# Building the PEER gate one-hot operands with group-wide broadcast instructions instead of per-token ones

A Trainium2 kernel in raw Bass, reviewed for correctness before it was run.

## The reference

~~~python
import jax, jax.numpy as jnp
from jax import lax
import numpy as np
D_MODEL = 1024
BATCH = 1
SEQ = 256
DEPTH = 2
CHUNK = 64
N_MIXERS = 2
N_ATTN_LAYERS = (DEPTH + 1) // 2
N_REC_LAYERS = DEPTH // 2
ATTN_HEADS = 16
HEAD_DIM = D_MODEL // ATTN_HEADS
LEFT_CHUNKS = 8
BAND = (LEFT_CHUNKS + 1) * CHUNK
REL_CLIP = 256
N_REL = 2 * REL_CLIP + 1
NEG_INF = -1e30
LRU_WIDTH = D_MODEL
LRU_HEADS = 4
LRU_BLOCK = LRU_WIDTH // LRU_HEADS
CONV_WIDTH = 4
LRU_C = 8.0
PEER_HEADS = 8
N_KEYS = 128
N_EXPERTS = N_KEYS * N_KEYS
PEER_TOPK = 16
D_KEY = 256
D_HALF = D_KEY // 2
PEER_TOKEN_BLOCK = 128
EPS = 1e-6
kernel_name = "hybrid_chunkattn_rglru_peer"
def rms_norm(x, g):
    xf = x.astype(jnp.float32)
    y = xf * lax.rsqrt(jnp.mean(xf * xf, axis=-1, keepdims=True) + EPS)
    return (y * g.astype(jnp.float32)).astype(x.dtype)
def rel_bias(table):
    i = jnp.arange(CHUNK)[:, None]
    j = jnp.arange(BAND)[None, :]
    dist = LEFT_CHUNKS * CHUNK + i - j
    idx = jnp.clip(dist, -REL_CLIP, REL_CLIP) + REL_CLIP
    return table[:, idx]
def chunk_attention(x, w_qkv, q_g, k_g, bias_table, w_out):
    b, s, _ = x.shape
    n_chunks = s // CHUNK
    q, k, v = jnp.split(x @ w_qkv, 3, axis=-1)
    q = rms_norm(q.reshape(b, s, ATTN_HEADS, HEAD_DIM), q_g)
    k = rms_norm(k.reshape(b, s, ATTN_HEADS, HEAD_DIM), k_g)
    v = v.reshape(b, s, ATTN_HEADS, HEAD_DIM)
    pad = ((0, 0), (LEFT_CHUNKS * CHUNK, 0), (0, 0), (0, 0))
    k_pad = jnp.pad(k, pad)
    v_pad = jnp.pad(v, pad)
    bias = rel_bias(bias_table).astype(jnp.float32)
    scale = HEAD_DIM ** -0.5
    key_off = jnp.arange(BAND)
    def one_chunk(c):
        start = c * CHUNK
        q_c = lax.dynamic_slice_in_dim(q, start, CHUNK, axis=1)
        k_c = lax.dynamic_slice_in_dim(k_pad, start, BAND, axis=1)
        v_c = lax.dynamic_slice_in_dim(v_pad, start, BAND, axis=1)
        scores = jnp.einsum('bqhd,bkhd->bhqk', q_c, k_c,
                            preferred_element_type=jnp.float32) * scale + bias
        valid = (key_off + start) >= LEFT_CHUNKS * CHUNK
        scores = jnp.where(valid, scores, NEG_INF)
        p = jax.nn.softmax(scores, axis=-1).astype(v.dtype)
        return jnp.einsum('bhqk,bkhd->bqhd', p, v_c)
    out = lax.map(one_chunk, jnp.arange(n_chunks))
    out = jnp.moveaxis(out, 0, 1).reshape(b, s, D_MODEL)
    return out @ w_out
def rglru_mixer(x, w_in, conv_w, conv_b, w_a, b_a, w_x, b_x, lam, w_out):
    b, s, _ = x.shape
    gate, u = jnp.split(x @ w_in, 2, axis=-1)
    u = lax.conv_general_dilated(
        u, conv_w[:, None, :], window_strides=(1,), padding=[(CONV_WIDTH - 1, 0)],
        dimension_numbers=('NWC', 'WIO', 'NWC'), feature_group_count=LRU_WIDTH) + conv_b
    uh = u.reshape(b, s, LRU_HEADS, LRU_BLOCK)
    r = jax.nn.sigmoid(jnp.einsum('bshi,hij->bshj', uh, w_a).reshape(b, s, LRU_WIDTH) + b_a)
    i = jax.nn.sigmoid(jnp.einsum('bshi,hij->bshj', uh, w_x).reshape(b, s, LRU_WIDTH) + b_x)
    log_a = -LRU_C * r.astype(jnp.float32) * jax.nn.softplus(-lam.astype(jnp.float32))
    a = jnp.exp(log_a)
    mult = jnp.sqrt(-jnp.expm1(2.0 * log_a))
    bx = mult * (i * u).astype(jnp.float32)
    def combine(left, right):
        a_l, b_l = left
        a_r, b_r = right
        return a_l * a_r, a_r * b_l + b_r
    _, h = lax.associative_scan(combine, (a, bx), axis=1)
    y = jax.nn.gelu(gate) * h.astype(x.dtype)
    return y @ w_out
def peer_ffn(h, w_q, sub_keys, u_tab, v_tab):
    b, s, d = h.shape
    t = b * s
    blocks = h.reshape(t // PEER_TOKEN_BLOCK, PEER_TOKEN_BLOCK, d)
    def one_block(xb):
        tb = xb.shape[0]
        q = (xb @ w_q).reshape(tb, PEER_HEADS, 2, D_HALF)
        s_half = jnp.einsum('thpc,pnc->thpn', q, sub_keys,
                            preferred_element_type=jnp.float32)
        top_s, top_i = lax.top_k(s_half, PEER_TOPK)
        cand = (top_s[:, :, 0, :, None] + top_s[:, :, 1, None, :]).reshape(
            tb, PEER_HEADS, PEER_TOPK * PEER_TOPK)
        best_s, best_c = lax.top_k(cand, PEER_TOPK)
        i1 = jnp.take_along_axis(top_i[:, :, 0], best_c // PEER_TOPK, axis=-1)
        i2 = jnp.take_along_axis(top_i[:, :, 1], best_c % PEER_TOPK, axis=-1)
        expert = i1 * N_KEYS + i2
        g = jax.nn.softmax(best_s, axis=-1)
        u_e = u_tab[expert]
        v_e = v_tab[expert]
        act = jax.nn.gelu(jnp.einsum('td,thkd->thk', xb, u_e,
                                     preferred_element_type=jnp.float32))
        return jnp.einsum('thk,thkd->td', (g * act).astype(xb.dtype), v_e)
    return lax.map(one_block, blocks).reshape(b, s, d)
def setup_inputs(seed: int = 0) -> dict:
    key = jax.random.key(seed)
    ks = jax.random.split(key, 24)
    f32 = jnp.float32
    NA, NR, W = N_ATTN_LAYERS, N_REC_LAYERS, LRU_WIDTH
    nrm = lambda k, shp, sc: jax.random.normal(k, shp, f32) * sc
    x = jax.random.normal(ks[0], (BATCH, SEQ, D_MODEL), f32)
    attn_norm_g = 1.0 + nrm(ks[1], (NA, D_MODEL), 0.05)
    attn_w_qkv = nrm(ks[2], (NA, D_MODEL, 3 * D_MODEL), D_MODEL ** -0.5)
    attn_q_g = 1.0 + nrm(ks[3], (NA, HEAD_DIM), 0.05)
    attn_k_g = 1.0 + nrm(ks[4], (NA, HEAD_DIM), 0.05)
    attn_rel_bias = nrm(ks[5], (NA, ATTN_HEADS, N_REL), 0.2)
    attn_w_out = nrm(ks[6], (NA, D_MODEL, D_MODEL), D_MODEL ** -0.5)
    rec_norm_g = 1.0 + nrm(ks[7], (NR, D_MODEL), 0.05)
    rec_w_in = nrm(ks[8], (NR, D_MODEL, 2 * W), D_MODEL ** -0.5)
    rec_conv_w = nrm(ks[9], (NR, CONV_WIDTH, W), CONV_WIDTH ** -0.5)
    rec_conv_b = nrm(ks[10], (NR, W), 0.02)
    rec_w_a = nrm(ks[11], (NR, LRU_HEADS, LRU_BLOCK, LRU_BLOCK), LRU_BLOCK ** -0.5)
    rec_b_a = nrm(ks[12], (NR, W), 0.02)
    rec_w_x = nrm(ks[13], (NR, LRU_HEADS, LRU_BLOCK, LRU_BLOCK), LRU_BLOCK ** -0.5)
    rec_b_x = nrm(ks[14], (NR, W), 0.02)
    a0 = jax.random.uniform(ks[15], (NR, W), f32, minval=0.9, maxval=0.999)
    base = a0 ** (1.0 / LRU_C)
    rec_lambda = jnp.log(base) - jnp.log1p(-base)
    rec_w_out = nrm(ks[16], (NR, W, D_MODEL), W ** -0.5)
    ffn_norm_g = 1.0 + nrm(ks[17], (DEPTH, D_MODEL), 0.05)
    peer_w_q = nrm(ks[18], (DEPTH, D_MODEL, PEER_HEADS * D_KEY), D_MODEL ** -0.5)
    peer_sub_keys = nrm(ks[19], (DEPTH, 2, N_KEYS, D_HALF), D_HALF ** -0.5)
    peer_u = nrm(ks[20], (DEPTH, N_EXPERTS, D_MODEL), D_MODEL ** -0.5)
    peer_v = nrm(ks[21], (DEPTH, N_EXPERTS, D_MODEL), D_MODEL ** -0.5)
    return {"x": x, "attn_norm_g": attn_norm_g, "attn_w_qkv": attn_w_qkv,
            "attn_q_g": attn_q_g, "attn_k_g": attn_k_g, "attn_rel_bias": attn_rel_bias,
            "attn_w_out": attn_w_out, "rec_norm_g": rec_norm_g, "rec_w_in": rec_w_in,
            "rec_conv_w": rec_conv_w, "rec_conv_b": rec_conv_b, "rec_w_a": rec_w_a,
            "rec_b_a": rec_b_a, "rec_w_x": rec_w_x, "rec_b_x": rec_b_x,
            "rec_lambda": rec_lambda, "rec_w_out": rec_w_out, "ffn_norm_g": ffn_norm_g,
            "peer_w_q": peer_w_q, "peer_sub_keys": peer_sub_keys,
            "peer_u": peer_u, "peer_v": peer_v}
def reference(x, attn_norm_g, attn_w_qkv, attn_q_g, attn_k_g, attn_rel_bias, attn_w_out,
              rec_norm_g, rec_w_in, rec_conv_w, rec_conv_b, rec_w_a, rec_b_a, rec_w_x,
              rec_b_x, rec_lambda, rec_w_out, ffn_norm_g, peer_w_q, peer_sub_keys,
              peer_u, peer_v):
    for layer in range(DEPTH):
        j = layer // N_MIXERS
        if layer % N_MIXERS == 0:
            x = x + chunk_attention(rms_norm(x, attn_norm_g[j]), attn_w_qkv[j], attn_q_g[j],
                                    attn_k_g[j], attn_rel_bias[j], attn_w_out[j])
        else:
            x = x + rglru_mixer(rms_norm(x, rec_norm_g[j]), rec_w_in[j], rec_conv_w[j],
                                rec_conv_b[j], rec_w_a[j], rec_b_a[j], rec_w_x[j], rec_b_x[j],
                                rec_lambda[j], rec_w_out[j])
        x = x + peer_ffn(rms_norm(x, ffn_norm_g[layer]), peer_w_q[layer], peer_sub_keys[layer],
                         peer_u[layer], peer_v[layer])
    return x
_drawn_inputs = setup_inputs
def setup_inputs(seed=0):
    import zlib
    import numpy as np
    out = dict(_drawn_inputs(seed))
    spreads = {}
    factors = {'attn_norm_g': 3.328,
     'attn_q_g': 6.174,
     'attn_k_g': 7.699,
     'rec_b_a': 26.443,
     'rec_b_x': 8.0,
     'ffn_norm_g': 8.0,
     'peer_w_q': 2.696,
     'peer_sub_keys': 2.686,
     'peer_u': 2.985,
     'peer_v': 2.701}
    for name, (base, spread) in spreads.items():
        noise = np.random.default_rng([zlib.crc32(name.encode()), seed]).standard_normal(out[name].shape)
        drawn = base * np.exp(spread * noise) if base else spread * noise
        out[name] = __import__('jax').numpy.asarray(drawn.astype(out[name].dtype))
    for name, factor in factors.items():
        out[name] = (out[name] * factor).astype(out[name].dtype)
    return out
~~~

## The kernel before

This version passed the check below.

Parts that the change does not touch are left out, as marked.

~~~python
from contextlib import ExitStack
import concourse.bass as bass
from concourse import mybir
F32 = mybir.dt.float32
F32R = mybir.dt.float32r
U32 = mybir.dt.uint32
ALU = mybir.AluOpType
ACT = mybir.ActivationFunctionType
AX = mybir.AxisListType.X
P = 128
SEQ = 256
D = 1024
TB = SEQ // P
KC = D // P
BANK = 512
EPS = 1e-6
HEADS = 16
HD = D // HEADS
CHUNK = 64
NEG = -1e30
PHEADS = 8
TOPK = 16
NKEYS = 128
RAW_SLOTS = 4
HI_SLOTS = 4
LO_SLOTS = 2
UNROLL = 4
TILES = NKEYS
HALF = TILES // 2
BODIES = HALF // UNROLL
GROUP = 4
GROUPS = SEQ // GROUP
W_SLOTS = 4
GATE_BANKS = 2
EXP_AT = 12
TURN_AT = 14
LRU_HEADS = 4
CONV = 4
LRU_C = 8.0
LOG1P_TERMS = 9
QKV_TILES, PROJ_TILES, UP_TILES = 3 * KC, KC, 2 * KC
AT_QKV = 0
AT_WOUT = AT_QKV + QKV_TILES
AT_WQ = [AT_WOUT + PROJ_TILES, 0]
AT_U = [AT_WQ[0] + UP_TILES, 0]
AT_WIN = AT_U[0] + 2 * TILES
AT_RWOUT = AT_WIN + UP_TILES
AT_WQ[1] = AT_RWOUT + PROJ_TILES
AT_U[1] = AT_WQ[1] + UP_TILES
STREAM = AT_U[1] + 2 * TILES
TURN = {"norm0": 0, "attn": 1, "norm1": 2, "norm2": 3, "norm3": 4}
SPLIT = {"norm0": 0, "attn": 1, "norm1": 2, "norm2": 3, "rec": 4, "norm3": 5}
ACT_COLS = NKEYS * SEQ
X_NORM = 30720
A_BIAS, A_S, A_P, A_PT, A_O = 0, 4096, 6144, 8192, 10240
A_QT, A_KT, A_SQ, A_QKV = 12288, 14336, 16384, 24576
P_QT, P_TOP, P_S, P_KEYS, P_HIT, P_HALF, P_TOPF, P_SLOT = 16384, 17408, 19456, 23552, 23808, 25856, 26368, 26624
R_R, R_A, R_TH, R_WA, R_GATE, R_UPAD, R_UC = 0, 4096, 6144, 8192, 16384, 18432, 20544
UPAD = SEQ + CONV
class Count:
    def __init__(self, sem):
        self.sem, self.n = sem, 0
    def up(self, ins):
        ins.then_inc(self.sem, 1)
        self.n += 1
        return self.n
def trunk(nc, x_in, norm_g, w_qkv, qk_g, rel_rows, w_out, w_in, rec_p, w_ax, rec_w_out, w_q,
          keys_t, u_t, v_t, out):
    ctx = ExitStack()
    with ctx:
        def sb(name, shape, dt=F32):
            return ctx.enter_context(nc.sbuf_tensor(name, shape, dt))
        def sem(name):
            return ctx.enter_context(nc.semaphore(name))
        big = sb("big", [P, ACT_COLS])
        x = sb("x", [P, TB, D])
        h_hi = sb("h_hi", [P, KC, SEQ], F32R)
        h_lo = sb("h_lo", [P, KC, SEQ], F32R)
        raw = sb("raw", [P, RAW_SLOTS, D])
        t_hi = sb("t_hi", [P, HI_SLOTS, D], F32R)
        t_lo = sb("t_lo", [P, LO_SLOTS, D], F32R)
        slotT = sb("slotT", [P, 3, SEQ])
        slot_hi = sb("slot_hi", [P, SEQ], F32R)
        hot1 = sb("hot1", [P, 2, GROUP, NKEYS], F32R)
        hot2 = sb("hot2", [P, 2, GROUP, 2, HALF], F32R)
        iota = sb("iota", [P, NKEYS])
        ident = sb("ident", [P, P])
        gains = sb("gains", [P, 4, KC])
        qkg = sb("qkg", [P, 2])
        recp = sb("recp", [P, KC, 8])
        stat = sb("stat", [P, 8])
        qstat = sb("qstat", [P, TB, 32])
        smax = sb("smax", [P, 2, 4])
        ssum = sb("ssum", [P, 2, 4])
        sinv = sb("sinv", [P, 4])
        gsum = sb("gsum", [P, 16])
        sp = sb("sp", [P, 4, KC])
        decay = sb("decay", [P, 2, KC])
        eps = sb("eps", [P, 1])
        ps = [ctx.enter_context(nc.psum_tensor(f"ps{i}", [P, BANK], F32)) for i in range(8)]
        def cols(a, n):
            return big[:, a:a + n]
        acts = big[:, :].rearrange("p (j t) -> p j t", t=SEQ)
        xn = cols(X_NORM, TB * D).rearrange("p (b d) -> p b d", b=TB)
        bias = cols(A_BIAS, 4096).rearrange("p (h j) -> p h j", h=HEADS)
        S = cols(A_S, 2048).rearrange("p (s h j) -> p s h j", s=2, h=4)
        Pr = cols(A_P, 2048).rearrange("p (s h j) -> p s h j", s=2, h=4)
        PT = cols(A_PT, 2048).rearrange("p (s b q) -> p s b q", s=2, b=8)
        O = cols(A_O, 2048).rearrange("p (b d) -> p b d", b=TB)
        QT = cols(A_QT, 2048).rearrange("p (c t) -> p c t", c=KC)
        KT = cols(A_KT, 2048).rearrange("p (c t) -> p c t", c=KC)
        qkv = cols(A_QKV, 6144).rearrange("p (b m) -> p b m", b=TB)
        qT = cols(P_QT, 1024).rearrange("p (s k t) -> p s k t", s=2, k=2)
        s_sb = cols(P_S, 4096).rearrange("p (h b k n) -> p h b k n", h=PHEADS, b=TB, k=2)
        keys = cols(P_KEYS, 2 * NKEYS).rearrange("p (k n) -> p k n", k=2)
        topv = cols(P_TOP, 512).rearrange("p (b h k j) -> p b h k j", b=TB, h=PHEADS, k=2)
        topi = cols(P_TOP + 512, 512).bitcast(U32).rearrange("p (b h k j) -> p b h k j", b=TB, h=PHEADS, k=2)
        bestv = cols(P_TOP + 1024, 256).rearrange("p (b h j) -> p b h j", b=TB, h=PHEADS)
        besti = cols(P_TOP + 1280, 256).bitcast(U32).rearrange("p (b h j) -> p b h j", b=TB, h=PHEADS)
        cand = cols(P_TOP + 1536, 512).rearrange("p (b c) -> p b c", b=TB)
        hit = cols(P_HIT, 2048).rearrange("p (k j) -> p k j", j=TOPK)
        half_u = cols(P_HALF, 256).bitcast(U32).rearrange("p (k m) -> p k m", k=2)
        half_f = cols(P_HALF + 256, 256).rearrange("p (k m) -> p k m", k=2)
        topf = cols(P_TOPF, 256).rearrange("p (h k j) -> p h k j", h=PHEADS, k=2)
        slot = cols(P_SLOT, 768).rearrange("p (w b m) -> p w b m", w=3, b=TB)
        w_hi = h_hi[:, 0:W_SLOTS, :]
        w_lo = h_lo[:, 0:W_SLOTS, :]
        gate = cols(R_GATE, 2048).rearrange("p (c t) -> p c t", c=KC)
        upad = cols(R_UPAD, KC * UPAD).rearrange("p (c t) -> p c t", c=KC)
        uc = cols(R_UC, 2048).rearrange("p (c t) -> p c t", c=KC)
        wax = cols(R_WA, 4096).rearrange("p (g h c m) -> p g h c m", g=2, h=LRU_HEADS, c=2)
        rg = cols(R_R, 4096).rearrange("p (g c t) -> p g c t", g=2, c=KC)
        ra = cols(R_A, 2048).rearrange("p (c t) -> p c t", c=KC)
        th = cols(R_TH, 2048).rearrange("p (c t) -> p c t", c=KC)
        x_in_sem, small_loaded, bias_loaded = sem("x_loaded"), sem("small_loaded"), sem("bias_loaded")
        keys_loaded, wax_loaded, stored = sem("keys_loaded"), sem("wax_loaded"), sem("stored")
        raw_loaded = [sem(f"raw_loaded{n}") for n in range(RAW_SLOTS)]
        hi_ready, lo_ready, tile_used = sem("tile_hi_ready"), sem("tile_lo_ready"), sem("tile_used")
        consts_set, const_step = sem("consts_set"), sem("const_step")
        ss_ready, rms_ready, xn_ready = sem("ss_ready"), sem("rms_ready"), sem("xn_ready")
        turned, h_hi_ready, h_lo_ready = sem("rows_turned"), sem("h_hi_ready"), sem("h_lo_ready")
        qkv_copied = sem("qkv_copied")
        qss_ready, qrms_ready, qn_ready = sem("qss_ready"), sem("qrms_ready"), sem("qn_ready")
        qk_psum, q_turned, k_turned = sem("qk_psum"), sem("q_turned"), sem("k_turned")
        masked, sc_psum, sc_ready, sc_max = sem("masked"), sem("sc_psum"), sem("sc_ready"), sem("sc_max")
        probs_ready, pt_psum, pt_ready = sem("probs_ready"), sem("pt_psum"), sem("pt_ready")
        pv_psum, o_ready = sem("pv_psum"), sem("o_ready")
        x_added = sem("x_added")
        q_copied, s_psum, s_copied = sem("q_copied"), sem("s_psum"), sem("s_copied")
        logits_ready, exp_ready, slots_ready = sem("logits_ready"), sem("exp_ready"), sem("slots_ready")
        slot_psum, slotT_ready = sem("slot_psum"), sem("slotT_ready")
        act_ready = sem("act_ready")
        hot_ready, gates_psum, gated = sem("hot_ready"), sem("gates_psum"), sem("gated")
        whi_ready, wlo_ready, x_stored = sem("whi_ready"), sem("wlo_ready"), sem("x_replaced")
        lam_exp, abs_ready = sem("lam_exp"), sem("lam_abs")
        rec_copied, conv_done = sem("rec_copied"), sem("conv_done")
        rg_psum, rg_ready, ra_ready, one_minus, mult_ready, y_ready = map(
            sem, ("rg_psum", "rg_ready", "decay_ready", "variance_ready", "mult_ready", "y_ready"))
        dve_step, act_step = sem("dve_step"), sem("act_step")
        block = ctx.enter_context(nc.Block())
        @block.sync
        def _(sp_):
            def tile(n, src):
                sp_.wait_ge(lo_ready, n + 1)
                sp_.dma_start(raw[:, n % RAW_SLOTS, :], src).then_inc(raw_loaded[n % RAW_SLOTS], 16)
            def tiles(n0, table, count):
                with sp_.Fori(0, count // UNROLL) as g:
                    for k in range(UNROLL):
                        sp_.wait_ge(lo_ready, g * UNROLL + (n0 + k + 1))
                        sp_.dma_start(raw[:, k, :], table[g * UNROLL + k]).then_inc(raw_loaded[k], 16)
            def qkv_tile(i):
                return w_qkv.rearrange("(c p) (m d) -> m c p d", p=P, d=D)[i // KC, i % KC]
            sp_.dma_start(x[:, :, :], x_in.rearrange("(b p) d -> p b d", p=P)).then_inc(x_in_sem, 16)
            for i in range(RAW_SLOTS):
                tile(AT_QKV + i, qkv_tile(i))
            for dst, src in ((gains[:, :, :], norm_g), (qkg[:, :], qk_g), (recp[:, :, :], rec_p)):
                sp_.dma_start(dst, src).then_inc(small_loaded, 16)
            for a, b, n in ((0, CHUNK, 3 * CHUNK), (CHUNK, P, 4 * CHUNK)):
                sp_.dma_start(bias[a:b, :, 0:n], rel_rows[a:b, :, 0:n]).then_inc(bias_loaded, 16)
            sp_.dma_start(keys, keys_t[0]).then_inc(keys_loaded, 16)
            for i in range(RAW_SLOTS, QKV_TILES):
                tile(AT_QKV + i, qkv_tile(i))
            tiles(AT_WOUT, w_out.rearrange("(c p) d -> c p d", p=P), PROJ_TILES)
            for l in range(2):
                tiles(AT_WQ[l], w_q[l], UP_TILES)
                tiles(AT_U[l], u_t[l], TILES)
                tiles(AT_U[l] + TILES, v_t[l], TILES)
                if l == 0:
                    tiles(AT_WIN, w_in, UP_TILES)
                    sp_.wait_ge(wlo_ready, TILES)
                    sp_.dma_start(wax, w_ax).then_inc(wax_loaded, 16)
                    sp_.dma_start(keys, keys_t[1]).then_inc(keys_loaded, 16)
                    tiles(AT_RWOUT, rec_w_out.rearrange("(c p) d -> c p d", p=P), PROJ_TILES)
            sp_.wait_ge(x_stored, 8)
            sp_.dma_start(out.rearrange("(b p) d -> p b d", p=P), x[:, :, :]).then_inc(stored, 16)
            sp_.wait_ge(stored, 16)
        @block.gpsimd
        def _(pool):
            pool.iota(iota[:, :], pattern=[[1, NKEYS]], base=0, channel_multiplier=0,
                      allow_small_or_imprecise_dtypes=True).then_inc(consts_set, 1)
            pool.memset(ident[:, :], 0.0).then_inc(const_step, 1)
# ... lines 202 to 206 left out
            with pool.Fori(0, STREAM // UNROLL) as g:
                for k in range(UNROLL):
                    pool.wait_ge(tile_used, g * UNROLL + (k + 1 + HI_SLOTS - LO_SLOTS))
                    pool.wait_ge(hi_ready, g * UNROLL + (k + 1))
                    pool.tensor_tensor(t_lo[:, k % LO_SLOTS, :], raw[:, k, :], t_hi[:, k, :].bitcast(F32),
                                       ALU.subtract).then_inc(lo_ready, 1)
        @block.scalar
        def _(act):
# ... lines 215 to 222 left out
            def h_hi_part(name, gain):
                for c in range(KC):
                    act.wait_ge(turned, 4 * TURN[name] + c % 4 + 1)
                    if c >= 4:
                        act.wait_ge(h_lo_ready, KC * SPLIT[name] + c - 3)
                    src = ps[c % 4][:, (c // 4) * SEQ:(c // 4 + 1) * SEQ]
                    act.activation(h_hi[:, c, :], src, ACT.Copy, scale=gain(c)).then_inc(h_hi_ready, 1)
            def norm(n):
# ... lines 231 to 272 left out
            def peer(l):
# ... lines 274 to 284 left out
                key_scores(l, PHEADS - 1)
                def gelu(g, k, half):
                    n0 = AT_U[l] + half * HALF
                    act.wait_ge(tile_used, g * UNROLL + (n0 + k + 1 + HI_SLOTS))
                    act.activation(big[:, bass.ds((g * UNROLL + half * HALF + k - 1) * SEQ, 2 * SEQ)], ps[k // 2][:, :],
                                   ACT.Gelu_apprx_tanh).then_inc(act_ready, 1)
                def up(half, a, b):
                    with act.Fori(a, b) as g:
                        for k in range(UNROLL):
                            next_hi(g, k, AT_U[l] + half * HALF)
                            if k % 2:
                                gelu(g, k, half)
                up(0, 0, EXP_AT)
                act.wait_ge(logits_ready, l + 1)
# ... lines 299 to 301 left out
                up(1, 0, BODIES)
                def gated_hi(at, k, count):
                    act.wait_ge(tile_used, count + (AT_U[l] + TILES - l * TILES + 1))
                    act.activation(w_hi[:, k, :], acts[:, at, :], ACT.Copy).then_inc(whi_ready, 1)
                for half in range(2):
                    if half == 0:
                        act.wait_ge(tile_used, AT_U[l] + TILES + HI_SLOTS)
                    act.wait_ge(gated, l * 2 * GROUPS + (half + 1) * GROUPS + GATE_BANKS)
                    for k in range(UNROLL):
                        gated_hi(half * HALF + k, k, l * TILES + half * HALF + k)
                    with act.Fori(0, BODIES - 1) as g:
                        for k in range(UNROLL):
                            next_hi(g, k, AT_U[l] + TILES + half * HALF)
                            gated_hi(g * UNROLL + (half * HALF + UNROLL + k), k, g * UNROLL + (l * TILES + half * HALF + UNROLL + k))
                    for k in range(UNROLL):
                        n = AT_U[l] + TILES + (half + 1) * HALF + k
# ... lines 318 to 322 left out
            def recurrent():
                norm(2)
                for i in range(8):
# ... lines 326 to 329 left out
                    if i < 4:
                        act.activation(upad[:, 2 * i:2 * i + 2, CONV - 1:CONV - 1 + SEQ], src, ACT.Copy).then_inc(rec_copied, 1)
                    else:
                        act.activation(gate[:, 2 * i - 8:2 * i - 6, :], src, ACT.Gelu_apprx_tanh).then_inc(rec_copied, 1)
                for i in range(8):
                    h, g = i // 2, i % 2
                    act.wait_ge(rg_psum, i + 1)
                    for c in range(2):
                        act.activation(rg[:, g, 2 * h + c, :], ps[i % 4][:, c * SEQ:(c + 1) * SEQ], ACT.Sigmoid,
                                       bias=recp[:, 2 * h + c, 5 + g:6 + g]).then_inc(rg_ready, 1)
                act.wait_ge(rg_ready, 16)
# ... lines 341 to 365 left out
        def _(dve):
# ... lines 367 to 369 left out
            def norm(n):
                for b in range(TB):
                    ins = dve.tensor_tensor_reduce(xn[:, b, :], x[:, b, :], x[:, b, :], 1.0, 0.0, ALU.mult, ALU.add, stat[:, b:b + 1])
                    if b == 0:
                        link(ins)
# ... lines 375 to 377 left out
                for b in range(TB):
                    dve.tensor_scalar(xn[:, b, :], x[:, b, :], stat[:, 4 + b:5 + b], None, ALU.mult).then_inc(xn_ready, 1)
                h_lo_part(f"norm{n}", lambda c: gains[:, n, c:c + 1])
            def h_lo_part(name, gain):
                for c in range(KC):
                    dve.wait_ge(h_hi_ready, KC * SPLIT[name] + c + 1)
                    src = ps[c % 4][:, (c // 4) * SEQ:(c // 4 + 1) * SEQ]
                    dve.scalar_tensor_tensor(out=h_lo[:, c, :], in0=src, scalar=gain(c), in1=h_hi[:, c, :].bitcast(F32),
                                             op0=ALU.mult, op1=ALU.subtract).then_inc(h_lo_ready, 1)
            def add_projection(m):
                dve.wait_ge(tile_used, (AT_WOUT, AT_RWOUT)[m] + PROJ_TILES + HI_SLOTS)
# ... lines 389 to 393 left out
            def attention():
                sq = cols(A_SQ, 2048)
                for b in range(TB):
                    dve.wait_ge(qkv_copied, 8)
                    qk = qkv[:, b, 0:2 * D]
                    link(dve.tensor_tensor(sq, qk, qk, ALU.mult))
                    dve.tensor_reduce(qstat[:, b, :], sq.rearrange("p (h d) -> p h d", d=HD), AX, ALU.add).then_inc(qss_ready, 1)
                    dve.wait_ge(qss_ready, b + 1)
                for b in range(TB):
                    dve.wait_ge(qrms_ready, b + 1)
                    link(dve.reciprocal(qstat[:, b, :], qstat[:, b, :]))
                    qk = qkv[:, b, 0:2 * D].rearrange("p (h d) -> p h d", d=HD)
                    dve.tensor_tensor(qk, qk, qstat[:, b, :].unsqueeze(2).to_broadcast([P, 32, HD]), ALU.mult).then_inc(qn_ready, 1)
                dve.memset(bias[0:CHUNK, :, 3 * CHUNK:4 * CHUNK], NEG).then_inc(masked, 1)
                for b in range(TB):
                    for m in range(2):
                        i = b * 4 + m
                        dve.wait_ge(qk_psum, i + 1)
                        dve.tensor_scalar(QT[:, 4 * m:4 * m + 4, b * P:(b + 1) * P],
                                          ps[i % 4][:, :].rearrange("p (c t) -> p c t", c=4), qkg[:, 0:1], None,
                                          ALU.mult).then_inc(q_turned, 1)
                dve.wait_ge(bias_loaded, 32)
                dve.wait_ge(masked, 1)
                def scores(s):
# ... lines 418 to 422 left out
                    for r in range(2):
                        dve.scalar_tensor_tensor(
                            out=S[:, s % 2, r:4:2, 0:w], in0=ps[2 * (s % 2) + r][:, :].rearrange("p (m j) -> p m j", m=2)[:, :, 0:w],
                            scalar=HD ** -0.5, in1=bias[:, 4 * g + r:4 * g + 4:2, 2 * P - w:2 * P], op0=ALU.mult,
                            op1=ALU.add).then_inc(sc_ready, 1)
                    dve.wait_ge(sc_ready, 2 * (s + 1))
                    dve.tensor_reduce(smax[:, s % 2, :], S[:, s % 2, :, 0:w], AX, ALU.max, negate=True).then_inc(sc_max, 1)
                def outputs(s):
# ... lines 431 to 434 left out
                    dve.tensor_tensor(O[:, b, g * 4 * HD:(g + 1) * 4 * HD].rearrange("p (h d) -> p h d", h=4),
                                      ps[6 + s % 2][:, 0:4 * HD].rearrange("p (h d) -> p h d", h=4),
                                      sinv[:, :].unsqueeze(2).to_broadcast([P, 4, HD]), ALU.mult).then_inc(o_ready, 1)
                    dve.wait_ge(o_ready, s + 1)
                scores(0)
# ... lines 440 to 445 left out
            def top16(values, index, source):
                for r in range(2):
                    half = slice(8 * r, 8 * r + 8)
                    for v, s in zip(values, source):
                        n = step.up(dve.max(v[:, half], s))
                    dve.wait_ge(step.sem, n)
                    for v, i, s in zip(values, index, source):
                        n = step.up(dve.max_index(i[:, half], v[:, half], s))
                    if r == 0:
                        dve.wait_ge(step.sem, n)
                        for v, s in zip(values, source):
                            n = step.up(dve.match_replace(s, v[:, half], s, -3e38))
                        dve.wait_ge(step.sem, n)
            def peer(l):
                n = 2 * l + 1
                norm(n)
                for h in range(PHEADS):
                    dve.wait_ge(s_copied, l * PHEADS + h + 1)
                    pairs = [(b, k) for b in range(TB) for k in range(2)]
                    top16([topv[:, b, h, k, :] for b, k in pairs], [topi[:, b, h, k, :] for b, k in pairs],
                          [s_sb[:, h, b, k, :] for b, k in pairs])
                    dve.wait_ge(step.sem, step.n)
                    for b in range(TB):
                        m = step.up(dve.tensor_tensor(
                            cand[:, b, :].rearrange("p (i j) -> p i j", i=TOPK),
                            topv[:, b, h, 0, :].unsqueeze(2).to_broadcast([P, TOPK, TOPK]),
                            topv[:, b, h, 1, :].unsqueeze(1).to_broadcast([P, TOPK, TOPK]), ALU.add))
                    dve.wait_ge(step.sem, m)
                    top16([bestv[:, b, h, :] for b in range(TB)], [besti[:, b, h, :] for b in range(TB)],
                          [cand[:, b, :] for b in range(TB)])
                    dve.wait_ge(step.sem, step.n)
                for b in range(TB):
                    flat = besti[:, b].rearrange("p h j -> p (h j)")
                    dve.tensor_single_scalar(half_u[:, 0, :], flat, 4, ALU.logical_shift_right)
                    link(dve.tensor_single_scalar(half_u[:, 1, :], flat, TOPK - 1, ALU.bitwise_and))
                    dve.tensor_copy(half_f, half_u)
                    link(dve.tensor_copy(topf, topi[:, b]))
                    hit4 = hit.rearrange("p (h k) j -> p h k j", h=PHEADS)
                    for k in range(2):
                        link(dve.tensor_tensor(hit, half_f[:, k, :].unsqueeze(2).to_broadcast([P, PHEADS * TOPK, TOPK]),
                                               iota[:, 0:TOPK].unsqueeze(1).to_broadcast([P, PHEADS * TOPK, TOPK]), ALU.is_equal))
                        link(dve.tensor_tensor(hit4, hit4, topf[:, :, k, :].unsqueeze(2).to_broadcast([P, PHEADS, TOPK, TOPK]), ALU.mult))
                        link(dve.tensor_reduce(slot[:, k, b, :], hit, AX, ALU.add))
                    ins = dve.tensor_tensor(slot[:, 2, b, :].rearrange("p (h j) -> p h j", h=PHEADS), bestv[:, b],
                                            bestv[:, b, :, 0:1].to_broadcast([P, PHEADS, TOPK]), ALU.subtract)
                    if b == 0:
                        link(ins)
                ins.then_inc(logits_ready, 1)
                dve.wait_ge(exp_ready, l + 1)
                w3 = slot[:, 2].rearrange("p b (h j) -> p (b h) j", h=PHEADS)
                link(dve.tensor_reduce(gsum[:, :], w3, AX, ALU.add))
                link(dve.reciprocal(gsum[:, :], gsum[:, :]))
                dve.tensor_tensor(w3, w3, gsum[:, :].unsqueeze(2).to_broadcast([P, TB * PHEADS, TOPK]), ALU.mult).then_inc(slots_ready, 1)
                dve.wait_ge(slot_psum, l + 1)
                dve.tensor_copy(slotT[:, 0:2, :].rearrange("p w t -> p (w t)"), ps[2][:, :])
                link(dve.tensor_copy(slot_hi[:, :], ps[3][:, 0:SEQ]))
                link(dve.tensor_tensor(slotT[:, 2, :], ps[3][:, 0:SEQ], slot_hi[:, :].bitcast(F32), ALU.subtract))
                def hot(g, k, half):
                    dve.wait_ge(gates_psum, g * UNROLL + ((l * 2 + half) * GROUPS + k + 1))
                    for t in range(GROUP):
                        at = bass.ds(g * (UNROLL * GROUP) + (k * GROUP + t), 1)
                        dve.tensor_scalar(hot1[:, k % 2, t, :], iota[:, :], slotT[:, 0, at], None, ALU.is_equal)
                        for part, w in enumerate((slot_hi[:, at].bitcast(F32), slotT[:, 2, at])):
                            ins = dve.tensor_scalar(hot2[:, k % 2, t, part, :], iota[:, 0:HALF], slotT[:, 1, at], w,
                                                    ALU.is_equal, ALU.mult)
                    ins.then_inc(hot_ready, 1)
                def apply(g, k, half):
                    dve.wait_ge(gates_psum, g * UNROLL + ((l * 2 + half) * GROUPS + k + 1 + GATE_BANKS))
                    a = acts[:, half * HALF:(half + 1) * HALF, bass.ds(g * (UNROLL * GROUP) + k * GROUP, GROUP)]
                    dve.tensor_tensor(a, a, ps[2 + k % 2][:, 0:GROUP * HALF].rearrange("p (t j) -> p j t", t=GROUP),
                                      ALU.mult).then_inc(gated, 1)
                def gated_lo(at, k, count):
                    dve.wait_ge(whi_ready, count + 1)
                    dve.tensor_tensor(w_lo[:, k, :], acts[:, at, :], w_hi[:, k, :].bitcast(F32), ALU.subtract).then_inc(wlo_ready, 1)
                hot(0, 0, 0)
                dve.wait_ge(act_ready, l * TILES // 2 + HALF // 2 + 2)
                with dve.Fori(0, BODIES - 1) as g:
                    for k in range(UNROLL):
                        hot(g, k + 1, 0)
                        apply(g, k, 0)
                for k in range(UNROLL):
                    if k < UNROLL - 1:
                        hot(BODIES - 1, k + 1, 0)
                    apply(BODIES - 1, k, 0)
                link(dve.tensor_scalar(slotT[:, 1, :], slotT[:, 1, :], -float(HALF), None, ALU.add))
                hot(0, 0, 1)
                dve.wait_ge(act_ready, (l + 1) * TILES // 2 + 2)
                for k in range(UNROLL):
                    gated_lo(k, k, l * TILES + k)
                with dve.Fori(0, BODIES - 1) as g:
                    for k in range(UNROLL):
                        hot(g, k + 1, 1)
                        apply(g, k, 1)
                        gated_lo(g * UNROLL + (UNROLL + k), k, g * UNROLL + (l * TILES + UNROLL + k))
                for k in range(UNROLL):
                    if k < UNROLL - 1:
                        hot(BODIES - 1, k + 1, 1)
                    apply(BODIES - 1, k, 1)
                with dve.Fori(0, BODIES) as g:
                    for k in range(UNROLL):
                        gated_lo(g * UNROLL + (HALF + k), k, g * UNROLL + (l * TILES + HALF + k))
                dve.wait_ge(tile_used, AT_U[l] + 2 * TILES + HI_SLOTS)
                for i in range(4):
                    b, n = i // 2, i % 2
                    dve.tensor_copy(x[:, b, n * BANK:(n + 1) * BANK], ps[4 + i][:, :]).then_inc(x_stored, 1)
                dve.wait_ge(x_stored, 4 * (l + 1))
            def softplus():
                lam = recp[:, :, 7]
                dve.wait_ge(lam_exp, 1)
                e, z, z2, acc = (sp[:, i, :] for i in (1, 2, 3, 0))
                link(dve.tensor_scalar(z, e, 2.0, None, ALU.add))
                link(dve.reciprocal(z, z))
                link(dve.tensor_tensor(z, z, e, ALU.mult))
                link(dve.tensor_tensor(z2, z, z, ALU.mult))
                link(dve.memset(acc, 1.0 / (2 * LOG1P_TERMS + 1)))
                for n in range(LOG1P_TERMS - 1, -1, -1):
                    link(dve.tensor_tensor(acc, acc, z2, ALU.mult))
                    link(dve.tensor_scalar(acc, acc, 1.0 / (2 * n + 1), None, ALU.add))
                link(dve.tensor_tensor(acc, acc, z, ALU.mult))
                link(dve.tensor_scalar(e, lam, -1.0, 0.0, ALU.mult, ALU.max))
                link(dve.scalar_tensor_tensor(out=z, in0=acc, scalar=2.0, in1=e, op0=ALU.mult, op1=ALU.add))
                dve.tensor_scalar(decay[:, 0, :], z, -LRU_C, None, ALU.mult)
                link(dve.tensor_scalar(decay[:, 1, :], z, LRU_C, None, ALU.mult))
            def recurrent():
                norm(2)
# ... lines 571 to 573 left out
                for i in range(4):
                    dve.wait_ge(rec_copied, i + 1)
                    for k in range(CONV):
                        for c in (2 * i, 2 * i + 1):
                            src = upad[:, c, k:k + SEQ]
                            if k == 0:
                                ins = dve.tensor_scalar(uc[:, c, :], src, recp[:, c, 0:1], recp[:, c, 4:5], ALU.mult, ALU.add)
                            else:
                                ins = dve.scalar_tensor_tensor(out=uc[:, c, :], in0=src, scalar=recp[:, c, k:k + 1], in1=uc[:, c, :],
                                                               op0=ALU.mult, op1=ALU.add)
                            if k == CONV - 1:
                                ins.then_inc(conv_done, 1)
# ... lines 586 to 588 left out
                dve.wait_ge(conv_done, 8)
                link(dve.tensor_tensor(rg[:, 1], rg[:, 1], uc, ALU.mult))
                link(dve.tensor_tensor(rg[:, 0], ra, ra, ALU.mult))
                dve.scalar_tensor_tensor(out=th, in0=rg[:, 0], scalar=1.0, in1=th, op0=ALU.add, op1=ALU.mult).then_inc(one_minus, 1)
                dve.wait_ge(mult_ready, 1)
                link(dve.tensor_tensor(rg[:, 1], rg[:, 1], th, ALU.mult))
                dve.wait_ge(rec_copied, 8)
                for c in range(KC):
                    link(dve.tensor_tensor_scan(uc[:, c, :], ra[:, c, :], rg[:, 1, c, :], 0.0, ALU.mult, ALU.add))
                    dve.tensor_tensor(rg[:, 0, c, :], uc[:, c, :], gate[:, c, :], ALU.mult).then_inc(y_ready, 1)
                for c in range(KC):
                    dve.wait_ge(h_hi_ready, KC * SPLIT["rec"] + c + 1)
                    dve.tensor_tensor(h_lo[:, c, :], rg[:, 0, c, :], h_hi[:, c, :].bitcast(F32), ALU.subtract).then_inc(h_lo_ready, 1)
                add_projection(1)
            dve.memset(eps[:, :], EPS).then_inc(consts_set, 1)
            for _ in range(GATE_BANKS):
                dve.sem_inc(gated, 1)
            dve.wait_ge(small_loaded, 48)
            softplus()
# ... lines 608 to 614 left out
        def _(pe):
            def turn(rows, ready):
                for m in range(KC // 2):
                    for c in (m, m + 4):
                        for b in range(TB):
                            pe.wait_ge(*ready(b))
                            a = (c // 4) * SEQ + b * P
                            ins = pe.transpose(ps[m][:, a:a + P], rows[:, b, c * P:(c + 1) * P], ident[:, :])
                    ins.then_inc(turned, 1)
            def norm(n):
                turn(xn, lambda b: (xn_ready, 2 * n + b + 1))
            def tile_is_ready(n):
                pe.wait_ge(hi_ready, n + 1)
                pe.wait_ge(lo_ready, n + 1 + RAW_SLOTS)
            def up_tile(k, o, split=None):
                for c in range(KC):
                    if split is not None:
                        pe.wait_ge(h_hi_ready, KC * split + c + 1)
                        pe.wait_ge(h_lo_ready, KC * split + c + 1)
# ... lines 634 to 638 left out
            def down_tile(k, a_hi, a_lo, bank, first, last):
                for b in range(TB):
                    t = slice(b * P, (b + 1) * P)
                    hi, lo = t_hi[:, k, :], t_lo[:, k % LO_SLOTS, :]
                    for i, (w, v) in enumerate(((a_hi, hi), (a_hi, lo), (a_lo, hi))):
                        for n in range(2):
                            ins = pe.matmul(ps[bank + 2 * b + n][:, :], w[:, t], v[:, n * BANK:(n + 1) * BANK],
# ... lines 646 to 713 left out
            def peer(l):
# ... lines 715 to 736 left out
                key_scores(PHEADS - 1)
                def up(g, k, half):
                    if k % 2 == 0:
                        pe.wait_ge(act_ready, g * 2 + (l * TILES // 2 + half * HALF // 2 + k // 2 + 1))
                    tile_is_ready(g * UNROLL + (AT_U[l] + half * HALF + k))
                    up_tile(k, ps[k // 2][:, (k % 2) * SEQ:(k % 2 + 1) * SEQ])
                def gates(g, k, half):
                    n = g * UNROLL + ((l * 2 + half) * GROUPS + k + 1)
                    pe.wait_ge(hot_ready, n)
                    pe.wait_ge(gated, n)
                    for t in range(GROUP):
                        for part in range(2):
                            ins = pe.matmul(ps[2 + k % 2][:, t * HALF:(t + 1) * HALF], hot1[:, k % 2, t, :], hot2[:, k % 2, t, part, :],
                                            start=(part == 0), stop=(part == 1))
                    ins.then_inc(gates_psum, 1)
                with pe.Fori(0, TURN_AT) as g:
                    for k in range(UNROLL):
# ... lines 754 to 767 left out
                for i in range(4):
                    b, n = i // 2, i % 2
                    pe.matmul(ps[4 + i][:, :], ident[:, :], x[:, b, n * BANK:(n + 1) * BANK], start=True, stop=False, skip_group_check=True)
                def down(g, k, half):
                    tile_is_ready(g * UNROLL + (AT_U[l] + TILES + half * HALF + k))
                    pe.wait_ge(wlo_ready, g * UNROLL + (l * TILES + half * HALF + k + 1))
                    down_tile(k, w_hi[:, k, :], w_lo[:, k, :], 4, False, False)
                with pe.Fori(0, BODIES) as g:
# ... lines 776 to 813 left out
def kernel(**inputs):
# ... lines 815 to 845 left out
    args = {k: nc.dram_tensor(k, v.shape, F32, kind="ExternalInput").ap() for k, v in arrays.items()}
    args["v_t"] = args["v_t"].rearrange("l i j d -> l j i d")
    args["out"] = nc.dram_tensor("out", (SEQ, D), F32, kind="ExternalOutput").ap()
# ... lines 849 to 852 left out
~~~

## The change

The gate stage needs two one-hot operands per group of four tokens. They were built with three `tensor_scalar` instructions per token, twelve per group. The change builds each group with three `tensor_tensor` instructions: one compare for `hot1`, one compare into a scratch tile `hit2`, and one multiply that spreads `hit2` over the high and low weight parts into `hot2`. The weight parts now sit side by side in `slot_w`, so one broadcast operand covers both, and the second compare is issued ahead of the wait on the PE to use idle time.

~~~diff
--- before.py
+++ after.py
@@ -78,10 +78,11 @@
         h_lo = sb("h_lo", [P, KC, SEQ], F32R)
         raw = sb("raw", [P, RAW_SLOTS, D])
         t_hi = sb("t_hi", [P, HI_SLOTS, D], F32R)
         t_lo = sb("t_lo", [P, LO_SLOTS, D], F32R)
-        slotT = sb("slotT", [P, 3, SEQ])
-        slot_hi = sb("slot_hi", [P, SEQ], F32R)
+        slotT = sb("slotT", [P, 2, SEQ])
+        slot_w = sb("slot_w", [P, SEQ, 2], F32R)
+        hit2 = sb("hit2", [P, GROUP, HALF])
         hot1 = sb("hot1", [P, 2, GROUP, NKEYS], F32R)
         hot2 = sb("hot2", [P, 2, GROUP, 2, HALF], F32R)
         iota = sb("iota", [P, NKEYS])
         ident = sb("ident", [P, P])
@@ -149,9 +150,9 @@
         q_copied, s_psum, s_copied = sem("q_copied"), sem("s_psum"), sem("s_copied")
         logits_ready, exp_ready, slots_ready = sem("logits_ready"), sem("exp_ready"), sem("slots_ready")
         slot_psum, slotT_ready = sem("slot_psum"), sem("slotT_ready")
         act_ready = sem("act_ready")
-        hot_ready, gates_psum, gated = sem("hot_ready"), sem("gates_psum"), sem("gated")
+        hit2_ready, hot_ready, gates_psum, gated = sem("hit2_ready"), sem("hot_ready"), sem("gates_psum"), sem("gated")
         whi_ready, wlo_ready, x_stored = sem("whi_ready"), sem("wlo_ready"), sem("x_replaced")
         lam_exp, abs_ready = sem("lam_exp"), sem("lam_abs")
         rec_copied, conv_done = sem("rec_copied"), sem("conv_done")
         rg_psum, rg_ready, ra_ready, one_minus, mult_ready, y_ready = map(
@@ -496,20 +497,25 @@
                 link(dve.tensor_reduce(gsum[:, :], w3, AX, ALU.add))
                 link(dve.reciprocal(gsum[:, :], gsum[:, :]))
                 dve.tensor_tensor(w3, w3, gsum[:, :].unsqueeze(2).to_broadcast([P, TB * PHEADS, TOPK]), ALU.mult).then_inc(slots_ready, 1)
                 dve.wait_ge(slot_psum, l + 1)
-                dve.tensor_copy(slotT[:, 0:2, :].rearrange("p w t -> p (w t)"), ps[2][:, :])
-                link(dve.tensor_copy(slot_hi[:, :], ps[3][:, 0:SEQ]))
-                link(dve.tensor_tensor(slotT[:, 2, :], ps[3][:, 0:SEQ], slot_hi[:, :].bitcast(F32), ALU.subtract))
+                dve.tensor_copy(slotT[:, :, :].rearrange("p w t -> p (w t)"), ps[2][:, :])
+                link(dve.tensor_copy(slot_w[:, :, 0], ps[3][:, 0:SEQ]))
+                link(dve.tensor_tensor(slot_w[:, :, 1], ps[3][:, 0:SEQ], slot_w[:, :, 0].bitcast(F32), ALU.subtract))
                 def hot(g, k, half):
-                    dve.wait_ge(gates_psum, g * UNROLL + ((l * 2 + half) * GROUPS + k + 1))
-                    for t in range(GROUP):
-                        at = bass.ds(g * (UNROLL * GROUP) + (k * GROUP + t), 1)
-                        dve.tensor_scalar(hot1[:, k % 2, t, :], iota[:, :], slotT[:, 0, at], None, ALU.is_equal)
-                        for part, w in enumerate((slot_hi[:, at].bitcast(F32), slotT[:, 2, at])):
-                            ins = dve.tensor_scalar(hot2[:, k % 2, t, part, :], iota[:, 0:HALF], slotT[:, 1, at], w,
-                                                    ALU.is_equal, ALU.mult)
-                    ins.then_inc(hot_ready, 1)
+                    n = g * UNROLL + ((l * 2 + half) * GROUPS + k + 1)
+                    at = bass.ds(g * (UNROLL * GROUP) + k * GROUP, GROUP)
+                    def one_hot(out_, width, row):
+                        shape = [P, GROUP, width]
+                        return dve.tensor_tensor(out_, iota[:, 0:width].unsqueeze(1).to_broadcast(shape),
+                                                 slotT[:, row, at].unsqueeze(2).to_broadcast(shape), ALU.is_equal)
+                    one_hot(hit2[:, :, :], HALF, 1).then_inc(hit2_ready, 1)
+                    dve.wait_ge(gates_psum, n)
+                    one_hot(hot1[:, k % 2], NKEYS, 0)
+                    dve.wait_ge(hit2_ready, n)
+                    shape = [P, GROUP, 2, HALF]
+                    dve.tensor_tensor(hot2[:, k % 2], hit2[:, :, :].unsqueeze(2).to_broadcast(shape),
+                                      slot_w[:, at, :].bitcast(F32).unsqueeze(3).to_broadcast(shape), ALU.mult).then_inc(hot_ready, 1)
                 def apply(g, k, half):
                     dve.wait_ge(gates_psum, g * UNROLL + ((l * 2 + half) * GROUPS + k + 1 + GATE_BANKS))
                     a = acts[:, half * HALF:(half + 1) * HALF, bass.ds(g * (UNROLL * GROUP) + k * GROUP, GROUP)]
                     dve.tensor_tensor(a, a, ps[2 + k % 2][:, 0:GROUP * HALF].rearrange("p (t j) -> p j t", t=GROUP),
~~~

## The check

The check is the build for the chip, then a run in the instruction-level simulator with its race detector on. The run must end, and the outputs must be finite and agree with the reference within bounds. The ways it can end:

A. it passes
B. a data race: two accesses to the same memory (SBUF, PSUM or DRAM) that nothing orders, a PSUM bank conflict among them
C. a semaphore race: a wait that different increments can meet, or an increment or clear that is not ordered with a wait and can change what the wait sees
D. deadlock or hang: instructions wait on each other for ever, whether the build finds the cycle, the simulator stops, or the run times out
E. NaN or inf turns up in an output or on the way
F. wrong values: finite, but they differ from the reference by more than the check allows
G. a read of memory that was never written or still holds another tile's data, or an access out of bounds
H. the build refuses the kernel: no space, an operand or instruction that the hardware rules do not allow, or a check of the builder such as low-precision accumulation
I. the chip stops the program with an error

## The review, before the run

**`hit2`, least trusted.** It is one buffer with no slot index. DVE writes it in `one_hot(hit2[:, :, :], HALF, 1).then_inc(hit2_ready, 1)`. DVE reads it in the multiply into `hot2[:, k % 2]`, which increments `hot_ready`.

- Read after write is closed by `dve.wait_ge(hit2_ready, n)`. Each half issues 1 + 15·4 + 3 = 64 calls of `hot`, equal to `GROUPS`. The j-th call therefore leaves `(l*2+half)*64 + j + 1`, which is exactly `n`.
- Write after write is closed, because the previous call already waited for its own `hit2_ready`.
- Write after read is not closed. The next compare overwrites `hit2` before any wait inside `hot`. The previous multiply signals only `hot_ready`, and DVE never waits on that.

The waits that stand between the two calls do not help. The loop order is `hot(j+1)`, `apply(j)`, `hot(j+2)`. `apply(j)` waits for `gates_psum` at base + j + 3. The offsets imply a head start of `GATE_BANKS` = 2, so this means the gates of group j are done. That implies the multiply of `hot(j)`, not of `hot(j+1)`. Between `hot(0, 0, 0)` and the first call in the loop there is only the `act_ready` wait, which concerns ACT. So consecutive uses of `hit2` are separated by DVE program order alone, in nearly every trip.

The open question is whether the detector accepts program order for a same-engine write after read. The rest of the file suggests it does not:

- `dve.wait_ge(qss_ready, b + 1)` at the end of the `sq` loop protects only the reuse of `sq`.
- In `top16`, the wait between `max_index` and `match_replace` protects only the in-place overwrite of the source.
- `dve.wait_ge(o_ready, s + 1)` appears to guard only the reuse of `sinv`.

No visible unsynchronised reuse of this kind exists in the passing version. The Trainium skill (page VectorE: DVE Perf Modes) says the drain between vector instructions is not a data-visibility fence, though its measurements cover read after write. In-order streaming may make the overwrite harmless in values, so the likely symptom is a race report.

**`hot1` and `hot2`.** These are double-buffered by `k % 2` and written after `dve.wait_ge(gates_psum, n)`, so gates j−2 have finished reading. The multiply's `hot_ready` also covers the earlier `hot1` compare through in-order completion, as the old code relied on. Safe.

**`slotT` and `slot_w`.** Setup is ordered by `link`. The `-float(HALF)` shift of `slotT[:, 1, :]` follows the last `apply` of half 0, which waits for gates 63 and hence for `hot` 63. Safe.

**Shapes.** The multiply uses [4, 2, 64] in the free dimensions for every operand. `hit4` already uses three free dimensions with a zero-step operand. `at` now covers 4 tokens starting at 16g + 4k, and the last group ends at 256. `slot_w[:, at, :]` steps 2 per token, matching its layout. The same-size bitcast of the strided `slot_w[:, :, 0]` should be accepted.

**Numerics.** A hit is 1.0 or 0.0, so the product is the weight or zero. Rounding the residual to F32R in `slot_w` instead of only on the write to `hot2` gives the same operand.

**Space.** The large tiles take 192 KiB, the slot, hit and hot tiles 13 KiB, and the small ones about 2.1 KiB. That is about 207.1 KiB against about 208 KiB usable (SBUF page of the Trainium skill), 1 KiB more than before. Tight, but it should fit.

**Deadlock and uninitialised reads.** `hit2_ready` is incremented before its own wait on the same queue, and the PE's waits are unchanged. `hit2` is fully written before each read. No cycle and no unwritten read.

Chances: A 0.29, B 0.60, C 0.01, D 0.01, E 0.005, F 0.02, G 0.01, H 0.05, I 0.005.

Forecast: B.

## The result

The version failed with a data race.

~~~text
RaceCondition: Single-core race (core 0)
WRITE(hit2) without proper synchronization with prior op READ(hit2) which is DVE instruction #411, but this WRITE is only synchronized with DVE instructions through #409.
Prior Instruction I-2598 : DVE TensorTensor wait:S[hit2_ready]>=1 out=[dt.float32r@hot2_set:[[1024, 128], [1, 512]]] in=[dt.float32@hit2_set:[[256, 128], [64, 4], [0, 2], [1, 64]], dt.float32@slot_w_set:[[512, 128], [1, 8], [0, 64]]] op=AluOpType.mult  update:S[hot_ready]++1
Current Instruction I-2605 : DVE TensorTensor out=[dt.float32@hit2_set:[[256, 128], [1, 256]]] in=[dt.float32@iota_set:[[128, 128], [0, 4], [1, 64]], dt.float32@slotT_set:R[DVE_tmp_2612][[512, 128], [1, 4], [0, 64]]] op=AluOpType.is_equal  update:S[hit2_ready]++1
~~~

## The repair

A later version passed the same check. Against the failing version:

~~~diff
--- before.py
+++ after.py
@@ -502,18 +502,20 @@
                 link(dve.tensor_copy(slot_w[:, :, 0], ps[3][:, 0:SEQ]))
                 link(dve.tensor_tensor(slot_w[:, :, 1], ps[3][:, 0:SEQ], slot_w[:, :, 0].bitcast(F32), ALU.subtract))
                 def hot(g, k, half):
                     n = g * UNROLL + ((l * 2 + half) * GROUPS + k + 1)
                     at = bass.ds(g * (UNROLL * GROUP) + k * GROUP, GROUP)
                     def one_hot(out_, width, row):
                         shape = [P, GROUP, width]
                         return dve.tensor_tensor(out_, iota[:, 0:width].unsqueeze(1).to_broadcast(shape),
                                                  slotT[:, row, at].unsqueeze(2).to_broadcast(shape), ALU.is_equal)
+                    if not (isinstance(n, int) and n == 1):
+                        dve.wait_ge(hot_ready, n - 1)
                     one_hot(hit2[:, :, :], HALF, 1).then_inc(hit2_ready, 1)
                     dve.wait_ge(gates_psum, n)
                     one_hot(hot1[:, k % 2], NKEYS, 0)
                     dve.wait_ge(hit2_ready, n)
                     shape = [P, GROUP, 2, HALF]
                     dve.tensor_tensor(hot2[:, k % 2], hit2[:, :, :].unsqueeze(2).to_broadcast(shape),
                                       slot_w[:, at, :].bitcast(F32).unsqueeze(3).to_broadcast(shape), ALU.mult).then_inc(hot_ready, 1)
                 def apply(g, k, half):
                     dve.wait_ge(gates_psum, g * UNROLL + ((l * 2 + half) * GROUPS + k + 1 + GATE_BANKS))
~~~

## Why

**The fault.** `hit2` is one scratch tile with no slot index, and every call of `hot` uses it twice. The first instruction fills it: `one_hot(hit2[:, :, :], HALF, 1).then_inc(hit2_ready, 1)`. The last one reads it, in the multiply into `hot2[:, k % 2]`, and increments `hot_ready`. The next call's compare overwrites `hit2` before any wait inside `hot`. No printed line of the failing version makes DVE wait on `hot_ready`, and after the first call of half 0 no semaphore orders the overwrites of that half after the previous multiply's read.

**How the message comes about.** The prior instruction carries `wait:S[hit2_ready]>=1`. The call's target is `n = g * UNROLL + ((l * 2 + half) * GROUPS + k + 1)`, and it equals 1 only for l = 0, half = 0, g = 0, k = 0. The prior read is therefore the multiply of `hot(0, 0, 0)`.

The current instruction takes `slotT` at an address held in `DVE_tmp_2612`, so it stands in a loop. The next call in code order is `hot(g, k + 1, 0)` with g = 0 and k = 0. Between the two stands only `dve.wait_ge(act_ready, l * TILES // 2 + HALF // 2 + 2)`, and that count comes from ACT.

The multiply is DVE #411, and DVE is known to have completed only through #409. A call holds three data instructions: the `hit2` compare, the `hot1` compare and the multiply. If they are numbered in sequence, #409 is the `hit2` compare, the very instruction that `dve.wait_ge(hit2_ready, n)` proves finished. The numbering is inferred, but it fits the message.

Later trips of half 0 have the same gap. In loop order `hot(j+1)`, `apply(j)`, `hot(j+2)`, the wait in `apply(j)` proves that the gates of group j are done, and so the multiply of `hot(j)`. It proves nothing of the multiply of `hot(j+1)`. In half 1 `gated_lo` adds a wait on ACT, and what that implies depends on PE lines left out above. The run stopped at the first pair, so no tool text shows the later ones.

**The repair.** Its two added lines are the whole change:

`if not (isinstance(n, int) and n == 1):`
`dve.wait_ge(hot_ready, n - 1)`

Each call increments `hot_ready` once, on its multiply, and the calls are numbered 1, 2, 3 and so on. A count of n − 1 therefore means that the previous call's multiply has completed and its read of `hit2` is over. The counting carries across halves and layers: `hot(0, 0, 1)` in layer 0 has n = 65 and waits for 64, and the first call of layer 1 has n = 129 and waits for 128.

The `if` skips only the first call of the kernel, which has no earlier reader. Inside a loop, n is an expression of g, so the wait is always issued.

This is a cure and not a silencing, because the wait is on the completion of the read itself. It cannot deadlock on its own, since the awaited multiply stands earlier on the same queue and does not depend on anything after it.

The shapes, the bitcasts, the `slot_w` layout and the space are unchanged by the repair. The later version passed with them, so they were not at fault.

**Not settled.** The evidence does not show whether the race ever gave a wrong value. Two slots for `hit2`, indexed by `k % 2`, would seem to be ordered by the wait in `apply`, but the further 1 KiB per partition on top of about 207.1 KiB would exceed the about 208 KiB usable; not run.

## On a chip

Nothing shown settles it: the Trainium skill (page "VectorE: DVE Perf Modes") measures stale reads for an unsynchronised read after write on this engine, while here a later write follows an earlier read, which it does not measure. The exposure looks small by the code, since in the loops the instruction of `apply` stands between the multiply and the next compare, and only `hot(0, 0, 0)` and the first call in the loop have nothing but a wait between them. If the overwrite did overtake the read, part of a group's `hot2` would carry the next group's one-hot pattern.

## The review in hindsight

The review was right in both cause and letter. The deciding step was to split the orderings on `hit2` into three and find one open: "Write after read is not closed. The next compare overwrites `hit2` before any wait inside `hot`." It then tested the waits between calls with numbers, and noted that between `hot(0, 0, 0)` and the first call in the loop only the `act_ready` wait stands. That is the pair the tool reported.

It also judged the detector's rule from the code, through waits such as `dve.wait_ge(qss_ready, b + 1)`, which would have no use if program order on DVE were enough. The places it called safe, such as the `hit2_ready` counts, the shapes and the space, are borne out by the later version's pass.

One small gap is that it did not remark that `apply` puts a DVE instruction between most pairs of calls. That may bear on harm in practice, not on the verdict.

## What to carry to other kernels

When a change adds a scratch tile that one engine both fills and reads on every trip, check three orderings: read after write, write after write, and write after read into the next trip. Here the wait on the producer's semaphore before the read covered the first two; for the third, look for a wait that implies the reader's completion before the tile is filled again. In this simulator's race detector, program order on DVE did not count as that wait. A wait that stands between the two calls helps only if its count implies the latest reader, not the one before it.
